# A change to a kernel

A Trainium2 kernel in raw Bass. Each change is traced through the code before it is run; then its result is given, and at the end why.

## The inputs

From the reference program:

~~~python
D_MODEL = 1024
BATCH = 1
SEQ = 512
DEPTH = 2
HEAD_DIM = 64
N_HEADS = D_MODEL // HEAD_DIM
SB_HEADS = N_HEADS // 2
NSA_HEADS = N_HEADS - SB_HEADS
NSA_KV_GROUPS = 2
FOX_HEADS = N_HEADS
CMP_LEN = 32
CMP_STRIDE = 16
SEL_LEN = 64
SEL_TOP = 16
WINDOW = 512
N_BRANCH = 3
Q_BLOCK = 128
ROPE_THETA = 500000.0
ROT_DIM = HEAD_DIM // 4
D_FF = 256 * ((8 * D_MODEL // 3 + 255) // 256)
CONV_WIDTH = 3
NORM_EPS = 1e-6
N_EVEN = (DEPTH + 1) // 2
N_ODD = DEPTH // 2
SB_W = SB_HEADS * HEAD_DIM
NSA_QW = NSA_HEADS * HEAD_DIM
NSA_KVW = NSA_KV_GROUPS * HEAD_DIM
EVEN_SPLITS = (SB_W, SB_W, SB_W, NSA_QW) + (NSA_KVW,) * 6 + (NSA_HEADS * N_BRANCH,)
EVEN_IN = sum(EVEN_SPLITS)
FOX_W = FOX_HEADS * HEAD_DIM
ODD_SPLITS = (FOX_W, FOX_W, FOX_W, FOX_HEADS)
ODD_IN = sum(ODD_SPLITS)
N_ATT_HEADS = 8
ATT_W = N_ATT_HEADS * HEAD_DIM
N_IDX_HEADS = 4
IDX_DIM = HEAD_DIM
INDEX_TOPK_MAX = 256
D_SSM = D_MODEL
SSM_HEAD_DIM = 64
N_SSM_HEADS = D_SSM // SSM_HEAD_DIM
N_GROUPS = 2
def setup_inputs(seed=0):
    out = dict(first_inputs(seed))
    for name, value in second_inputs(seed + 1).items():
        if name != "x":
            out[name + "_2"] = value
    return out
def setup_inputs(seed=0):
    import zlib
    import numpy as np
    out = dict(_drawn_inputs(seed))
    spreads = {}
    factors = {'attn_norm': 3.016,
     'ev_cmp_pos_k': 8.0,
     'ffn_conv_b': 3.983,
     'final_norm': 2.742,
     'b_ada_2': 2.801,
     'norm_g_2': 3.016,
     'conv_b_2': 8.0,
     'd_skip_2': 3.855,
     'ssm_norm_g_2': 4.88}
    for name, (base, spread) in spreads.items():
        noise = np.random.default_rng([zlib.crc32(name.encode()), seed]).standard_normal(out[name].shape)
        drawn = base * np.exp(spread * noise) if base else spread * noise
        out[name] = jnp.asarray(drawn.astype(out[name].dtype))
    for name, factor in factors.items():
        out[name] = (out[name] * factor).astype(out[name].dtype)
    return out
~~~

## The kernel

This version passes the check below. Parts that the changes do not touch are left out, as marked.

~~~python
from collections import namedtuple
from contextlib import ExitStack
import numpy as np
import concourse.bass as bass
from concourse import mybir
F32 = mybir.dt.float32
F32R = mybir.dt.float32r
BF16 = mybir.dt.bfloat16
ALU = mybir.AluOpType
ACT = mybir.ActivationFunctionType
AX = mybir.AxisListType
P = 128
D = 1024
KD = D // P
SEQ = 512
NT = SEQ // P
DH = 64
# ... lines 18 to 199 left out
        for _ in steps:
            pass
def spread(*counts):
    return [i for _, i in sorted(((step + 0.5) / n, i) for i, n in enumerate(counts) for step in range(n))]
# ... lines 204 to 242 left out
    def mark(self, key=None, n=1):
        self.count += n
        assert key is None or key not in self.at, key
        self.at[key] = self.count
        return self.sem, n
# ... lines 248 to 254 left out
    def take(self, pe, key, pool=ALL_BANKS):
        n = self.turn.get(pool, 0)
        self.turn[pool] = n + 1
        place = pool[n % len(pool)]
        if place in self.last:
            name, count = self.known["drained"][self.last[place]] if self.known else (next(iter(self.signals)), 1)
            pe.wait_ge(self.signals[name].sem, count)
        self.last[place] = key
        self.at[key] = place
        return self.places[place]
    def __getitem__(self, key):
        return self.places[self.known["at"][key] if self.known else 0]
    def drain(self, key, name):
        self.drained[key] = (name, self.signals[name].count)
SIGNALS = ["bank_filled", "act_made", "dve_made", "pool_made"]
def build(nc, ins, out, known=None, final=False):
# ... lines 271 to 278 left out
    with ExitStack() as ctx:
# ... lines 280 to 298 left out
        signals = {name: Signal(ctx.enter_context(nc.semaphore(name)), known and known["signals"][name], final)
                   for name in SIGNALS}
        filled, act_made, dve_made, pool_made = (signals[n] for n in SIGNALS)
        places = dict(enumerate(psum))
        places[NBANK] = last_bank
        banks = Banks(places, signals, known)
# ... lines 305 to 320 left out
        def cstb(name):
            o, w = CB[name]
            return cb[:, o:o + w]
# ... lines 324 to 326 left out
        class Area:
            def __init__(self, base=0):
                self.at = base
            def take(self, *shape):
                n = int(np.prod(shape))
                a = arena[:, self.at:min(self.at + n, ARENA)]
                self.at += n
                assert self.at <= ARENA, self.at
                if len(shape) == 2:
                    a = a.rearrange("p (a b) -> p a b", a=shape[0])
                elif len(shape) == 3:
                    a = a.rearrange("p (a b c) -> p a b c", a=shape[0], b=shape[1])
                return a
# ... lines 340 to 346 left out
            def take16(self, n):
                a = arena[:, self.at:self.at + n // 2].bitcast(BF16)
                self.at += n // 2
                return a
# ... lines 351 to 353 left out
        def mm(pe, *args, done=None, ends=None, **kw):
            i = pe.matmul(*args, **kw)
            if done is not None:
                i.then_inc(*filled.mark(done))
                if ends is not None:
                    filled.at["panel", ends] = filled.count
            elif ends is not None:
                i.then_inc(*filled.mark(("panel", ends)))
            return i
# ... lines 363 to 369 left out
        def tile_of(pe):
# ... lines 371 to 374 left out
            if kinds[panel] == "split":
                if j == 0:
                    pe.wait_ge(*(pool_made if panel in lo_on_pool else dve_made)["w_lo", panel])
# ... lines 378 to 407 left out
        def keep_up(eng, who, key, ahead=PARTS - 1):
# ... lines 409 to 412 left out
            while split_at[who] <= min(upto, len(splits) - 1):
# ... lines 414 to 425 left out
                elif (who == "pool") == (p in lo_on_pool):
                    eng.wait_ge(*act_made["w_hi", p])
                    eng.tensor_tensor(wparts[:, slot, 1, :, :], ring[:, p % RAW, :, :],
                                      wparts[:, slot, 0, :, :].bitcast(F32), ALU.subtract)\
                       .then_inc(*(pool_made if who == "pool" else dve_made).mark(("w_lo", p)))
# ... lines 431 to 454 left out
        def act_square(act, key, src, k, ring, waits, scale=1.0, depth=4):
            for w in waits:
                act.wait_ge(*w)
            if k >= depth:
                act.wait_ge(*pool_made[key, "sum", max(1, k - depth)])
            act.activation(ring[:, k % depth, :], src[:, k, :], ACT.Square, scale=scale)\
               .then_inc(*act_made.mark((key, "sq", k)))
        def pool_sum(pool, key, dst, ring, k, depth=4):
# ... lines 463 to 465 left out
            if k > 1:
                pool.wait_ge(*pool_made[key, "sum", k - 1])
            pool.tensor_tensor(dst, ring[:, 0, :] if k == 1 else dst, ring[:, k % depth, :], ALU.add)\
                .then_inc(*pool_made.mark((key, "sum", k)))
        def pe_by_token(pe, key, sums, weight, last):
            pe.wait_ge(*pool_made["means"])
            pe.wait_ge(*pool_made[last])
# ... lines 473 to 476 left out
        def dve_inverse(dve, key, r):
            dve.wait_ge(*filled[key, "ms"])
            dve.tensor_scalar(r, banks[key, "ms"][:, 0:NT], EPS, None, ALU.add).then_inc(*dve_made.mark((key, "eps")))
# ... lines 480 to 518 left out
        def shifted_norm(key, gain, shift, free, sums=None):
# ... lines 520 to 555 left out
        def softmax_maps(key, maps, Pb, PT, mx, sm, ready, two=ALL_BANKS, out=ALL_BANKS, dve_every=2):
# ... lines 557 to 619 left out
            def dve_part(dve):
                for i in range(M + 3):
# ... lines 622 to 645 left out
                    if i >= 3:
# ... lines 647 to 651 left out
                        if m["add"] is not None:
                            dve.wait_ge(*m["add"])
                            dve.scalar_tensor_tensor(out=m["out"], in0=o, scalar=sm(j), in1=m["out"], op0=ALU.mult,
                                                     op1=ALU.add).then_inc(*dve_made.mark((key, "out", j)))
# ... lines 656 to 661 left out
        def turned(key, src, dst, n, waits, free=()):
# ... lines 663 to 707 left out
        def project(items, ready, rtmp, vt, table=None, vt_free=None, pool=ALL_BANKS, norm=None, first=False, summed=False):
# ... lines 709 to 749 left out
            def drained(eng, i):
# ... lines 751 to 765 left out
                if norm is None:
                    eng.activation(dst, src, ACT.Copy, scale=it.get("scale", 1.0)).then_inc(*made.mark(mark))
                else:
                    r = rstd[0:src.shape[0], norm.slot, :]
                    eng.scalar_tensor_tensor(out=dst, in0=src, scalar=it.get("scale", 1.0), in1=r, op0=ALU.mult,
                                             op1=ALU.mult).then_inc(*made.mark(mark))
# ... lines 772 to 878 left out
        def act_conv_start(act, key, n, cv, src, w, b):
            act.activation(cv, src, ACT.Identity, bias=b, scale=w).then_inc(*act_made.mark((key, "tap", n)))
# ... lines 881 to 889 left out
        def rope_parts(key, n, dst, table, width=SEQ, pool=ALL_BANKS, made=act_made):
# ... lines 891 to 896 left out
            def dve_part(dve, tmp):
# ... lines 898 to 903 left out
                dve.tensor_tensor(dst, dst, tmp, ALU.add).then_inc(*dve_made.mark((key, "roped", n)))
# ... lines 905 to 926 left out
        def pool_means(pool):
            pool.memset(mean_of[:, 0:1], 1.0 / D).then_inc(*pool_made.mark("mean_d"))
            pool.memset(mean_of[:, 1:2], 2.0 / D).then_inc(*pool_made.mark("means"))
# ... lines 930 to 952 left out
        def dve_x(dve):
# ... lines 954 to 958 left out
            dve.tensor_scalar(r, mean0, EPS, None, ALU.add).then_inc(*dve_made.mark(("h0", "eps")))
# ... lines 960 to 986 left out
        B = Area(A.at)
# ... lines 988 to 990 left out
        B = Area(A.at)
# ... lines 992 to 1093 left out
        def act_cmp(act):
            for qt in range(NT):
                act.wait_ge(*dve_made["csub", qt, 1])
                act.activation(cpx, cpx, ACT.Exp).then_inc(*act_made.mark(("cexp", qt)))
# ... lines 1098 to 1109 left out
        def dve_cmp(dve):
            for qt in range(NT):
# ... lines 1112 to 1130 left out
                dve.tensor_reduce(den, by_head(cpx), AX.X, ALU.add).then_inc(*dve_made.mark(("cden", qt)))
# ... lines 1132 to 1134 left out
                dve.tensor_tensor(den, den, dzero, ALU.add).then_inc(*dve_made.mark(("cd1", qt)))
# ... lines 1136 to 1194 left out
        for b in range(2):
            for qt in range(NT):
                for h in range(8):
# ... lines 1198 to 1200 left out
                    maps.append(dict(
# ... lines 1202 to 1208 left out
                        add=dve_made["cout", qt] if b == 0 else dve_made["nsa", "out", qt * 8 + h]))
# ... lines 1210 to 1216 left out
        def pe_sb(pe):
# ... lines 1218 to 1228 left out
            def sums(h, kt):
# ... lines 1230 to 1234 left out
                if not last:
# ... lines 1236 to 1238 left out
                    if not both:
                        pe.wait_ge(*pool_made["later", h, kt])
# ... lines 1241 to 1261 left out
        def act_sb(act):
            def head(h, kt):
# ... lines 1264 to 1268 left out
                act.activation(za[kt], za[kt], ACT.Exp, scale=-1.0).then_inc(*act_made.mark(("z2", h, kt)))
            def weights(h, kt):
# ... lines 1271 to 1273 left out
                act.activation(aa[kt], from_kt(banks["z", h, kt], kt), ACT.Exp).then_inc(*act_made.mark(("a", h, kt)))
# ... lines 1275 to 1313 left out
        def pool_sb(pool):
            for step in range(SB * STEPS + 4):
                h, r = divmod(step, STEPS)
                if h < SB and r == 4:
# ... lines 1318 to 1321 left out
                    pool.tensor_tensor(later1, sp[2][:, P:2 * P], sp[3], ALU.add).then_inc(*pool_made.mark(("later", h, 1)))
                    pool.wait_ge(*dve_made["sp", h, 1])
                    pool.tensor_tensor(later0[:, 0:P], sp[1][:, P:2 * P], sp[2][:, 0:P], ALU.add)\
                        .then_inc(*pool_made.mark(("later0", h)))
                    pool.wait_ge(*pool_made["later", h, 1])
                    pool.tensor_tensor(later0[:, P:2 * P], sp[1][:, 2 * P:3 * P], later1, ALU.add)\
                        .then_inc(*pool_made.mark(("later", h, 0)))
# ... lines 1329 to 1348 left out
        def ffn(layer, norm, nxt, arena_free):
            key = f"f{layer}"
            scale = rstd[:, norm.slot, :]
# ... lines 1352 to 1498 left out
        def act_f(act):
# ... lines 1500 to 1502 left out
            act.activation(lf[0:16, :], lf[0:16, :], ACT.Exp, scale=-1.0).then_inc(*act_made.mark("f2"))
# ... lines 1504 to 1596 left out
        def dve_xn(dve):
# ... lines 1598 to 1603 left out
            dve.tensor_scalar(r2, r2, EPS, None, ALU.add).then_inc(*dve_made.mark("ms2+"))
# ... lines 1605 to 1613 left out
        def pool_y(pool, k):
# ... lines 1615 to 1617 left out
            pool.tensor_tensor(xT[:, k, :], xT[:, k, :], rstd[:, 0, :], ALU.mult).then_inc(*pool_made.mark(("xn", "r", k)))
            pool.wait_ge(*pool_made["xn", "r", k])
            pool.tensor_scalar(xT[:, k, :], xT[:, k, :], col("final_norm", 0, k), None, ALU.mult)\
                .then_inc(*pool_made.mark(("xn", "y", k)))
        then(pe=pe_xn, act=act_xn, dve=dve_xn)
        ROPE32 = ("perm32", rot[:, 0, :], rot[:, 1, :])
        def block2(l, nxt, hfree, arena_free):
# ... lines 1625 to 1635 left out
            xbc = A.take(12, SEQ)
# ... lines 1637 to 1639 left out
            mask = A.take16(3 * SEQ)
# ... lines 1641 to 1649 left out
            PT = A.take(3, SEQ)
# ... lines 1651 to 1653 left out
            def act_vdw(act):
                act.wait_ge(*filled[K + "vdw", 0])
                bank = banks[K + "vdw", 0]
                act.activation(vt_wi[0:4, :], bank[96:100, :], ACT.Copy, scale=0.5).then_inc(*act_made.mark((K + "wi", "T", 0)))
                act.activation(vt_v[0:DH, :], bank[0:DH, :], ACT.Copy).then_inc(*act_made.mark((K + "v", "T", 0)))
            def dve_vdw(dve):
                dve.wait_ge(*filled[K + "vdw", 0])
                dve.wait_ge(*act_made[K + "v", "T", 0])
                dve.tensor_scalar(dts[0:16, 0, :], banks[K + "vdw", 0][DH:DH + 16, :], dtb, None, ALU.add)\
# ... lines 1663 to 1678 left out
            later = [item(K + "q", n, "rope", q[:, n, :], scale=SCALE) for n in range(4)]
# ... lines 1680 to 1684 left out
            def conv(chunks, silu_now, pool=ALL_BANKS):
                def pe_conv(pe):
                    for n in chunks:
                        linear = pe_linear_steps(pe, K + "xbc", n, hT, KD, None, pool)
                        for _ in range(3):
                            next(linear, None)
                            yield
                def silu(act, n):
                    act.wait_ge(*dve_made[K + "xbc", "taps", n, 2])
                    act.activation(xbc[:, n, :], xbc[:, n, :], ACT.Silu).then_inc(*act_made.mark((K + "xbc", "silu", n)))
                def act_conv(act):
                    for i, n in enumerate(chunks):
                        keep_up(act, "act", (K + "xbc", n))
# ... lines 1698 to 1701 left out
                        act_bank(act, (K + "xbc", n))
                        act_conv_start(act, K + "xbc", n, xbc[:, n, :], banks[K + "xbc", n][:, :], xw(3, n),
# ... lines 1704 to 1707 left out
                def dve_conv(dve):
                    for n in chunks:
                        keep_up(dve, "dve", (K + "xbc", n))
                        yield
                        yield
                        dve_conv_taps(dve, K + "xbc", n, xbc[:, n, :], banks[K + "xbc", n][:, :],
                                      [xw(2, n), xw(1, n), xw(0, n)])
                        banks.drain((K + "xbc", n), "dve_made")
                        yield
                def pool_conv(pool):
                    for n in chunks:
                        keep_up(pool, "pool", (K + "xbc", n))
# ... lines 1720 to 1723 left out
            def late_silu(act):
                for n in CONVS[EARLY:]:
                    act.wait_ge(*dve_made[K + "xbc", "taps", n, 2])
                    act.activation(xbc[:, n, :], xbc[:, n, :], ACT.Silu).then_inc(*act_made.mark((K + "xbc", "silu", n)))
# ... lines 1728 to 1731 left out
            def act_dt(act):
# ... lines 1733 to 1736 left out
                act.activation(t, t, ACT.Exp, scale=-1.0).then_inc(*act_made.mark(K + "d2"))
                act.wait_ge(*act_made[K + "d2"])
                act.activation(t, t, ACT.Ln, bias=1.0).then_inc(*act_made.mark(K + "d3"))
                act.activation(small[0:16, 160:161], col("a_log", l, 0, 16), ACT.Exp)\
                   .then_inc(*act_made.mark(K + "ea"))
                for t in range(NT):
                    s = slice(t * P, (t + 1) * P)
                    act.wait_ge(*dve_made[K + "acs", t])
                    act.activation(dts[0:16, 2, s], dts[0:16, 3, s], ACT.Exp, scale=-1.0,
                                   bias=dts[0:16, 3, t * P + P - 1:t * P + P]).then_inc(*act_made.mark((K + "ds", t)))
            def dve_dt_sums(dve):
                dt, t, acs = dts[0:16, 0, :], dts[0:16, 1, :], dts[0:16, 3, :]
                dve.wait_ge(*act_made[K + "ea"])
                dve.scalar_tensor_tensor(out=dt, in0=dt, scalar=0.0, in1=t, op0=ALU.max, op1=ALU.add)\
# ... lines 1751 to 1755 left out
                for c in range(NT):
                    s = slice(c * P, (c + 1) * P)
                    dve.tensor_tensor_scan(acs[:, s], cst("ones")[0:16, :], t[:, s], 0.0, ALU.mult, ALU.add)\
                       .then_inc(*dve_made.mark((K + "acs", c)))
            def pe_index(pe):
                pe.wait_ge(*dve_made[K + "kki", "roped", 0])
                pe.wait_ge(*act_made[K + "ki low"])
                for qt in range(1, NT):
                    W = (qt + 1) * P
                    for h in range(4):
                        r = slice(DH * (h % 2), DH * (h % 2) + DH)
                        bank = banks.take(pe, (K + "ix", qt, h), POOLS[1])
                        mm(pe, bank[:, 0:W], lhsT=qi[r, h // 2, qt * P:W], rhs=ki_of[h % 2][:, 0:W], start=True, stop=True,
                           done=(K + "ix", qt, h))
                        yield
            def act_index(act):
                for qt in range(1, NT):
                    W = (qt + 1) * P
                    for h in range(4):
# ... lines 1775 to 1778 left out
                        act.activation(relu[:, i % 2, 0:W], banks[K + "ix", qt, h][:, 0:W], ACT.Relu, scale=SCALE)\
# ... lines 1780 to 1782 left out
            def dve_index(dve):
                dve.wait_ge(*dve_made[K + "wi", "turned", 0])
                for qt in range(1, NT):
                    W = (qt + 1) * P
                    sc = score[:, qt - 1, 0:W]
                    for h in range(4):
# ... lines 1789 to 1793 left out
                        else:
                            dve.wait_ge(*dve_made[K + "sc", qt, h - 1])
                            j = dve.scalar_tensor_tensor(out=sc, in0=relu[:, i % 2, 0:W], scalar=w, in1=sc,
                                                         op0=ALU.mult, op1=ALU.add)
                        j.then_inc(*dve_made.mark((K + "sc", qt, h)))
                        yield
            def dve_top(dve):
                dve.wait_ge(*dve_made[K + "sc", NT - 1, 3])
                for qt in range(1, NT):
                    W = (qt + 1) * P
                    sc = score[:, qt - 1, 0:W]
                    dve.wait_ge(*pool_made[K + "adm", qt])
# ... lines 1806 to 1817 left out
            def pool_index(pool):
                for qt in range(1, NT):
                    for h in range(4):
                        if h == 3:
                            d = score[:, qt - 1, qt * P:(qt + 1) * P]
                            pool.wait_ge(*dve_made[K + "sc", qt, 3])
                            pool.affine_select(out=d, in_=d, compare_op=ALU.is_ge, fill=NEG, base=0,
                                               pattern=[[-1, P]], channel_multiplier=1)\
                                .then_inc(*pool_made.mark((K + "adm", qt)))
                        yield
            maps = []
            for qt in range(NT):
                for h in range(8):
                    r = slice(DH * (h % 2), DH * (h % 2) + DH)
                    W = (qt + 1) * P
                    if qt == 0:
                        ms = [(identb, cstb("causal"), 0, ())]
                    else:
                        ms = [(identb, mask[:, (qt - 1) * SEQ:(qt - 1) * SEQ + W], 0, (dve_made[K + "mask", qt],))]
                    maps.append(dict(qk=[(q[r, h // 2, qt * P:W], k_of[h % 2][:, 0:W])], width=W, masks=ms,
                                     v=lambda t: v[:, t, :], out=onat[:, qt, h * DH:(h + 1) * DH],
                                     gate=None, add=None))
            dsa = softmax_maps(K + "dsa", maps, Pb, PT, lambda i: small_cols(32, i), lambda i: small_cols(36, i, 6),
                               [dve_made[K + "v", "turned", 0], act_made[K + "k high"]], *POOLS[1:], dve_every=DSA_EVERY)
            bn = hv[:, 0:2, :].rearrange("p a (t w) -> p (a t) w", t=2)
            cbt = hv[:, 2:4, :]
            natd = rstd[:, 0, 0:192].rearrange("p (a t c) -> p a t c", a=3, t=NT)
            lastd = rstd[:, 0, 192:256].rearrange("p (a t) -> p a t", a=16)
            acs3 = rstd[:, 1, 0:256].bitcast(BF16)
            mid = rstd[0:16, 1, 256:512].bitcast(BF16)
            cd = small[:, 168:232].rearrange("p (h t) -> p h t", h=16)
            def pe_before(pe):
# ... lines 1850 to 1860 left out
                mm(pe, bank[:, 0:16 * NT], lhsT=cst("ones")[0:16, 0:P], rhs=lastd[0:16, :, :].rearrange("p a b -> p (a b)"),
                   start=True, stop=True, done=(K + "last", 0))
                yield
                for g in range(2):
                    pe.wait_ge(*act_made[K + "xbc", "silu", 8 + g])
                    pe.wait_ge(*act_made[K + "xbc", "silu", 10 + g])
                    bank = banks.take(pe, (K + "cb", g), POOLS[0])
                    for t in range(NT):
                        s = slice(t * P, (t + 1) * P)
                        mm(pe, bank[:, s], lhsT=xbc[:, 8 + g, s], rhs=xbc[:, 10 + g, s], start=True, stop=True,
# ... lines 1871 to 1873 left out
                    for t in range(NT):
                        s = slice(t * P, (t + 1) * P)
                        tp(pe, bank[:, s], xbc[:, 8 + g, s], ident, done=(K + "bn", g) if t == NT - 1 else None)
                    yield
            def act_before(act):
                acs, left = dts[0:16, 3, :], dts[0:16, 1, :]
                act.wait_ge(*pool_made[K + "zero"])
                act.activation(acs3[0:16, :], acs, ACT.Copy).then_inc(*act_made.mark((K + "part", 1)))
                yield
                act.wait_ge(*pool_made[K + "left", 0])
                act.activation(mid, left, ACT.Copy).then_inc(*act_made.mark((K + "part", 2)))
                act.activation(acs3[32:48, :], left, ACT.Copy).then_inc(*act_made.mark((K + "part", 3)))
                act.wait_ge(*filled[K + "last", 0])
                act.activation(cd.rearrange("p a b -> p (a b)"), banks[K + "last", 0][:, 0:16 * NT], ACT.Exp)\
# ... lines 1888 to 1890 left out
                act.wait_ge(*pool_made[K + "left", 1])
                act.activation(acs3[64:80, :], left, ACT.Copy).then_inc(*act_made.mark(K + "acs3"))
                act.wait_ge(*dve_made[K + "sc", NT - 1, 3])
                for g in range(2):
                    act.wait_ge(*filled[K + "cb", g])
                    act.activation(cbt[:, g, :], banks[K + "cb", g][:, :], ACT.Copy)\
# ... lines 1897 to 1905 left out
            def dve_before(dve):
                if l == 0:
                    dve.wait_ge(*pool_made["xn", "y", KD - 1])
                last = dts[0:16, 3, P - 1:SEQ:P].rearrange("p (a t) -> p a t", a=1).to_broadcast([16, 16, NT])
                dve.tensor_tensor(lastd[0:16, :, :], last,
                                  ident[0:16, 0:16].rearrange("p (h c) -> p h c", c=1).to_broadcast([16, 16, NT]),
# ... lines 1912 to 1918 left out
            def pool_before(pool):
# ... lines 1920 to 1922 left out
                pool.memset(acs3[0:96, :], 0.0).then_inc(*pool_made.mark(K + "zero"))
                pool.wait_ge(*act_made[K + "part", 1])
                pool.tensor_tensor(left, acs, acs3[0:16, :], ALU.subtract).then_inc(*pool_made.mark((K + "left", 0)))
                yield
                pool.wait_ge(*act_made[K + "part", 3])
                pool.tensor_tensor(left, left, mid, ALU.subtract).then_inc(*pool_made.mark((K + "left", 1)))
                yield
            def gates():
                def pe_gates(pe):
                    for n in range(4):
                        linear = pe_linear_steps(pe, K + "ga", n, hT, KD, None, POOLS[0])
                        for _ in range(3):
# ... lines 1935 to 1946 left out
                def dve_gates(dve):
                    for n in range(4):
                        keep_up(dve, "dve", (K + "ga", n))
                        for _ in range(3):
                            yield
                def pool_gates(pool):
                    for n in range(4):
                        keep_up(pool, "pool", (K + "ga", n))
                        for _ in range(3):
# ... lines 1956 to 1966 left out
            def pool_queries(pool):
                for i, _ in enumerate(queries_pool(pool)):
# ... lines 1969 to 1974 left out
            strands = (
                one_after_the_other(queries,
                                    (one_step(act_dt), one_step(lambda pe: None), one_step(dve_dt_sums)),
                                    early, woven(spread(3 * (12 - EARLY), 6), late, before), gates(), (late_silu,)),
                one_after_the_other((act_index, pe_index, dve_index, pool_index), (None, None, dve_top)),
                dsa)
            index_steps, rounds = 4 * (NT - 1), TOPK // 8
            first = 3 * len(later) + 2 + 3 * EARLY - index_steps
            order = [1, 0] * index_steps + spread(first, rounds)
            order += spread(3 * 5 + 4, rounds, 8) + spread(3 * 4 + 2, rounds, 8) + spread(3 * 2 + 1, 0, 19)
            then(alternate(order, *strands))
            def pe_ot(pe):
                pe.wait_ge(*dve_made[K + "dsa", "out", 31])
# ... lines 1988 to 1992 left out
            def dve_ot(dve):
                for k in range(4):
                    dve.wait_ge(*act_made[K + "ga", "silu", k])
                    dve.wait_ge(*filled[K + "ot", k])
                    dve.tensor_tensor(oT[:, k, :], oT[:, k, :], banks[K + "ot", k][:, :], ALU.mult)\
                       .then_inc(*dve_made.mark((K + "ot", k)))
                    banks.drain((K + "ot", k), "dve_made")
            then(pe=pe_ot, dve=dve_ot)
            A = Area(work)
# ... lines 2002 to 2008 stand in the diff
                for n in range(KD):
                    pe.wait_ge(*act_made[K + "xbc", "silu", n])
                for t in range(NT):
                    for half in range(2):
                        bank = banks.take(pe, (K + "xt", t, half))
                        for j in range(4):
                            tp(pe, bank[:, j * P:(j + 1) * P], xbc[:, half * 4 + j, t * P:(t + 1) * P], ident,
                               done=(K + "xt", t, half) if j == 3 else None)
                for g in range(2):
                    pe.wait_ge(*act_made[K + "bn", g])
                for t in range(NT - 1):
                    if t < FIRST:
                        pe_linear(pe, K + "z", t, hT, KD, None)
                    for g in range(2):
                        pe.wait_ge(*dve_made[K + "xds", t, g])
# ... lines 2024 to 2033 stand in the diff
                    for t in range(NT):
                        mm(pe, bank[:, t * P:(t + 1) * P], lhsT=acs3[0:96, t * P:(t + 1) * P],
                           rhs=cstb("sel")[0:96, h:h + 1].to_broadcast([96, P]), start=False, stop=False)
# ... lines 2037 to 2081 stand in the diff
                return natd[:, row, t, 8 * g:8 * g + 8].rearrange("p (h c) -> p h c", c=1).to_broadcast([P, 8, DH])
            def dve_ssd(dve):
                keep_up(dve, "dve", (K + "z", 0))
                for t in range(NT):
                    for g in range(2):
                        dve.wait_ge(*filled[K + "xt", t, g])
                        d = xd[:, t, g * 512:(g + 1) * 512].rearrange("p (h c) -> p h c", h=8)
                        dve.tensor_tensor(d, banks[K + "xt", t, g][:, :].rearrange("p (h c) -> p h c", h=8),
                                          heads_of(None, t, g, 0), ALU.mult).then_inc(*dve_made.mark((K + "xd", t, g)))
                        banks.drain((K + "xt", t, g), "dve_made")
                for t in range(NT - 1):
                    if t < FIRST:
                        keep_up(dve, "dve", (K + "z", t))
                    for g in range(2):
                        d = xd[:, t, g * 512:(g + 1) * 512].rearrange("p (h c) -> p h c", h=8)
                        dve.wait_ge(*dve_made[K + "xd", t, g])
                        if t:
                            dve.wait_ge(*filled[K + "st", t - 1, g])
                        dve.tensor_tensor(xds[:, g, :].rearrange("p (h c) -> p h c", h=8), d, heads_of(None, t, g, 2),
                                          ALU.mult).then_inc(*dve_made.mark((K + "xds", t, g)))
                    for g in range(2):
                        dst = st[:, t, g * 512:(g + 1) * 512]
                        bank = banks[K + "st", t, g][:, :]
                        if t == 0:
                            dve.wait_ge(*filled[K + "st", t, g])
                            dve.tensor_copy(dst, bank).then_inc(*dve_made.mark((K + "st", t, g)))
                        else:
                            dve.wait_ge(*act_made[K + "cd"])
                            dve.wait_ge(*dve_made[K + "st", t - 1, g])
                            prev = st[:, t - 1, g * 512:(g + 1) * 512].rearrange("p (h c) -> p h c", h=8)
                            decay = cd[:, 8 * g:8 * g + 8, t:t + 1].to_broadcast([P, 8, DH])
                            dve.tensor_tensor(dst.rearrange("p (h c) -> p h c", h=8), prev, decay, ALU.mult)\
                               .then_inc(*dve_made.mark((K + "std", t, g)))
                            dve.wait_ge(*dve_made[K + "std", t, g])
                            dve.wait_ge(*filled[K + "st", t, g])
                            dve.tensor_tensor(dst, dst, bank, ALU.add).then_inc(*dve_made.mark((K + "st", t, g)))
                        banks.drain((K + "st", t, g), "dve_made")
                for g in range(2):
# ... lines 2120 to 2126 stand in the diff
                        if c:
# ... lines 2128 to 2145 stand in the diff
            mg = A.take_r(2, KD, SEQ)
            sq2 = Area().take(KD, SEQ)
            ys_hi = Area(xbc_at).take_r(KD, SEQ)
            ys_lo = Area().take_r(KD, SEQ)
            oa = Area(xbc_at + KD * SEQ).take_r(4, SEQ), Area(oT_at).take_r(4, SEQ)
            gn = K + "gn"
            def pe_group(pe, g):
                pe_by_token(pe, (gn, g), rstd[:, g, :], 1, (gn, "sum", 4 * g + 3))
            def pe_spread(pe, g):
                pe_all_partitions(pe, (gn, g), rstd[:, g, :], (NBANK,))
# ... lines 2156 to 2160 left out
            def pool_gate(pool):
                for k in range(KD):
# ... lines 2163 to 2165 left out
                    if j > 1:
                        pool.wait_ge(*pool_made[gn, "sum", k - 1])
                    if j:
                        pool.tensor_tensor(dst, sq2[:, k - 1, :] if j == 1 else dst, sq2[:, k, :], ALU.add)\
                            .then_inc(*pool_made.mark((gn, "sum", k)))
            def act_gate(act):
                act.wait_ge(*filled[K + "y", KD - 1])
                for i in range(KD):
                    if i >= 3:
                        act_bank(act, (K + "z", i))
                        act.wait_ge(*dve_made[K + "gated", i - 3])
                    src = sil[:, i % 3, :] if i < FIRST else banks[K + "z", i][:, :]
                    act.activation(sil[:, i % 3, :], src, ACT.Silu).then_inc(*act_made.mark((K + "sil", i)))
                    if i >= FIRST:
                        banks.drain((K + "z", i), "act_made")
                    if i < 4:
                        act_hi(act, oa[0][:, i, :], oT[:, i, :], (K + "oa", i))
                    act.wait_ge(*dve_made[K + "gated", i])
                    act.activation(sq2[:, i, :], xbc[:, i, :], ACT.Square).then_inc(*act_made.mark((K + "gn", "sq", i)))
            def dve_gate(dve):
                dve.wait_ge(*filled[K + "y", KD - 1])
# ... lines 2187 to 2193 stand in the diff
                        dve_lo(dve, oa[0][:, i, :], oa[1][:, i, :], oT[:, i, :], (K + "oa", i))
            then(pe=pe_gate, act=act_gate, dve=dve_gate, pool=pool_gate)
            AHEAD = {0: "ya", 4: "gla"}
            def root_of(g):
                return roots[:, NT * g:NT * g + NT]
            def act_gn(act):
                for k in range(KD):
                    if k in AHEAD:
                        keep_up(act, "act", (K + AHEAD[k], 0))
                    if k == 0:
# ... lines 2204 to 2207 left out
            def dve_gn(dve):
                for k in range(KD):
# ... lines 2210 to 2219 left out
                    dve.scalar_tensor_tensor(out=hv[:, k % 4, :], in0=xbc[:, k, :], scalar=col("ssm_g", l, k),
# ... lines 2221 to 2242 left out
            def act_merge(act):
                for n in range(0, KD, 2):
                    for m in (n, n + 1):
                        keep_up(act, "act", (K + "ya", m))
                    for m in (n, n + 1):
# ... lines 2248 to 2255 left out
                        act.wait_ge(*pool_made[K + "mg", m])
                        act_hi(act, mg[:, 0, m, :], sg[:, m % 2, 0, :], (K + "mg", m))
            def dve_merge(dve):
                for n in range(0, KD, 2):
                    for m in (n, n + 1):
                        keep_up(dve, "dve", (K + "ya", m))
                    for m in (n, n + 1):
# ... lines 2263 to 2269 left out
                        dve.wait_ge(*pool_made[K + "mg", m])
                        dve_lo(dve, mg[:, 0, m, :], mg[:, 1, m, :], sg[:, m % 2, 0, :], (K + "mg", m))
            def pool_merge(pool):
                for n in range(KD):
                    for j in range(2):
                        pool.wait_ge(*dve_made[K + "tg", n, j])
                    pool.tensor_tensor(sg[:, n % 2, 0, :], sg[:, n % 2, 0, :], sg[:, n % 2, 1, :], ALU.add)\
                        .then_inc(*pool_made.mark((K + "mg", n)))
# ... lines 2278 to 2285 left out
        y_nat = A.take(NT, D)
        r_fin = roots[:, 0:NT]
        LAST = slice((KD - 1) * P, D)
        def pe_out(pe):
# ... lines 2290 to 2299 left out
            for key, src, made in (("first", rstd[:, 0, :], pool_made["fin", "sum", KD - 2]),
# ... lines 2301 to 2303 left out
                for t in range(NT):
                    mm(pe, bank[:, t:t + 1], lhsT=src[:, t * P:(t + 1) * P], rhs=mean_of[:, 0:1], start=True, stop=True,
                       done=(key, "ms") if t == NT - 1 else None)
            turn(KD - 1)
        def act_out(act):
            for n in range(KD):
                keep_up(act, "act", ("L1out", n))
                act_square(act, "fin", xT, n, hv, [dve_made["L1out", "x", n]])
                act.activation(xg[:, n, :], xT[:, n, :], ACT.Copy, scale=col("final_g", 0, n))\
# ... lines 2313 to 2316 left out
            for t in range(2):
                act.activation(y_nat[:, t, 0:LAST.start], y_nat[:, t, 0:LAST.start], ACT.Copy, scale=r_fin[:, t:t + 1])\
                   .then_inc(*act_made.mark(("y", t)))
        def dve_out(dve):
            def keep(n):
                dve.wait_ge(*filled["back", n])
                dve.tensor_copy(y_nat[:, :, n * P:(n + 1) * P], banks["back", n][:, :].rearrange("p (t c) -> p t c", t=NT))\
                   .then_inc(*dve_made.mark(("back", n)))
                banks.drain(("back", n), "dve_made")
            for n in range(KD):
                dve_bank(dve, ("L1out", n))
                x = xT[:, n, :]
                dve.scalar_tensor_tensor(out=x, in0=banks["L1out", n][:, :], scalar=mod[:, 40 + n:41 + n], in1=x,
                                         op0=ALU.mult, op1=ALU.add).then_inc(*dve_made.mark(("L1out", "x", n)))
# ... lines 2331 to 2335 left out
            dve.tensor_scalar(first, banks["first", "ms"][:, 0:NT], EPS, None, ALU.add).then_inc(*dve_made.mark("first"))
# ... lines 2337 to 2339 left out
            dve.tensor_tensor(r_fin, first, banks["fin", "ms"][:, 0:NT], ALU.add).then_inc(*dve_made.mark(("fin", "eps")))
# ... lines 2341 to 2345 left out
            dve.tensor_tensor(y_nat[:, :, LAST], banks["back", KD - 1][:, :].rearrange("p (t c) -> p t c", t=NT),
                              r_fin.rearrange("p (t c) -> p t c", c=1).to_broadcast([P, NT, P]), ALU.mult)\
# ... lines 2348 to 2360 left out
        def _(sp):
            for t in range(NT):
                sp.dma_start(x_nat[:, t, :], x_in[t * P:(t + 1) * P, :]).then_inc(x_landed[t], 16)
            for i in range(n_panels):
                if i >= RAW:
                    old = i - RAW
                    kind = kinds[old]
                    lo_made = pool_made if old in lo_on_pool else dve_made
# ... lines 2369 to 2383 left out
        def _(act):
# ... lines 2385 to 2389 left out
        def _(pe):
# ... lines 2391 to 2393 left out
        def _(dve):
# ... lines 2395 to 2397 left out
        def _(pool):
# ... lines 2399 to 2403 left out
def pack_stream(inputs):
# ... lines 2405 to 2407 left out
    for t, (name, layer, row, cols) in enumerate(tiles):
# ... lines 2409 to 2413 left out
        elif cols[-1] - cols[0] == len(cols) - 1:
# ... lines 2415 to 2447 left out
def kernel(**inputs):
# ... lines 2449 to 2455 left out
    def program(known, final=False):
# ... lines 2457 to 2459 left out
        out = nc.dram_tensor("out_dram", (SEQ, D), F32, kind="ExternalOutput").ap()
        return nc, build(nc, ins, out, known, final)
    _, known = program(None)
    _, known = program(known)
    nc, _ = program(known, final=True)
    r = run(nc, [{n + "_dram": a for n, a in arrays.items()}], core_ids=[0])
    return np.asarray(r.results[0]["out_dram"]).reshape(1, SEQ, D)
~~~

## The check

Each version is built for the chip and then run in the instruction-level simulator with its race detector on. The run must end, and the outputs must be finite and agree with the reference within bounds. A version can fail by a data race, a semaphore race, a deadlock, NaN or inf, wrong values, a read of memory that it has not written, or a refusal by the build. The simulator fills memory that was never written with NaN and refuses most reads of bytes that still belong to an earlier tile.

## Change 1, to the kernel above

~~~diff
--- before.py
+++ after.py
@@ -2002,7 +2002,8 @@
             xd = A.take(NT, D)
             st = A.take(3, D)
             B = Area()
-            xds, eb, dg, ce = (B.take(2, SEQ) for _ in range(4))
+            eb, dg = B.take(2, SEQ), B.take(4, SEQ)
+            xds = dg[:, 2:4, :]
             sil = Area(gate_at).take(3, SEQ)
             FIRST = 3
             def pe_ssd(pe):
@@ -2024,10 +2025,12 @@
                         bank = banks.take(pe, (K + "st", t, g))
                         mm(pe, bank[:, :], lhsT=bn[:, t, g * P:(g + 1) * P], rhs=xds[:, g, :], start=True, stop=True,
                            done=(K + "st", t, g))
+                def spread_pair(c):
+                    bank = banks.take(pe, (K + "bc", c))
+                    pair = cstb("selneg")[0:96, 2 * c:2 * c + 2].rearrange("p (h w) -> p h w", w=1)
+                    mm(pe, bank[:, :], lhsT=pair.to_broadcast([96, 2, DH]), rhs=acs3[0:96, :],
+                       start=True, stop=True, done=(K + "bc", c))
                 def spread(h):
-                    bank = banks.take(pe, (K + "bc", h))
-                    mm(pe, bank[:, :], lhsT=cstb("selneg")[0:96, h:h + 1].to_broadcast([96, P]), rhs=acs3[0:96, :],
-                       start=True, stop=True, done=(K + "bc", h))
                     bank = banks.take(pe, (K + "seg", h))
                     mm(pe, bank[:, :], lhsT=cstb("selneg")[0:96, h:h + 1].to_broadcast([96, P]), rhs=acs3[0:96, :],
                        start=True, stop=False)
@@ -2037,45 +2040,49 @@
                         mm(pe, bank[:, t * P:(t + 1) * P], lhsT=identb, rhs=cstb("later"), start=False, stop=t == NT - 1,
                            done=(K + "seg", h) if t == NT - 1 else None)
                 pe.wait_ge(*act_made[K + "acs3"])
-                spread(0)
-                spread(1)
-                pe.wait_ge(*dve_made[K + "st", NT - 2, 1])
                 for c in range(KD):
-                    heads = 2 * c, 2 * c + 1
+                    if c == 0:
+                        spread_pair(0)
+                        spread(0)
+                        spread(1)
+                        pe.wait_ge(*dve_made[K + "st", NT - 2, 1])
+                    if c + 1 < KD:
+                        spread_pair(c + 1)
+                        spread(2 * c + 2)
+                        spread(2 * c + 3)
+                    bank = banks.take(pe, (K + "yo", c))
+                    for t in range(1, NT):
+                        s = slice(t * P, (t + 1) * P)
+                        mm(pe, bank[:, s], lhsT=st[:, t - 1, c * P:(c + 1) * P], rhs=xbc[:, 10 + c // 4, s], start=True,
+                           stop=True, done=(K + "yo", c) if t == NT - 1 else None)
                     bank = banks.take(pe, (K + "y", c))
-                    for h in heads:
+                    for h in (2 * c, 2 * c + 1):
+                        r = slice(DH * (h % 2), DH * (h % 2) + DH)
                         pe.wait_ge(*dve_made[K + "g", h])
-                        pe.wait_ge(*pool_made[K + "ce", h])
-                    for t in range(NT):
-                        s = slice(t * P, (t + 1) * P)
-                        for h in heads:
-                            r = slice(DH * (h % 2), DH * (h % 2) + DH)
-                            mm(pe, bank[r, s], lhsT=xd[:, t, h * DH:(h + 1) * DH], rhs=dg[:, h % 2, s], start=True,
-                               stop=(t == 0), skip_group_check=True)
-                        for h in heads if t else ():
-                            r = slice(DH * (h % 2), DH * (h % 2) + DH)
-                            mm(pe, bank[r, s], lhsT=st[:, t - 1, h * DH:(h + 1) * DH], rhs=ce[:, h % 2, s],
-                               start=False, stop=True, skip_group_check=True,
+                        for t in range(NT):
+                            s = slice(t * P, (t + 1) * P)
+                            mm(pe, bank[r, s], lhsT=xd[:, t, h * DH:(h + 1) * DH], rhs=dg[:, h % 4, s], start=True, stop=True,
                                done=(K + "y", c) if t == NT - 1 and h % 2 else None)
-                    for h in (2 * c + 2, 2 * c + 3):
-                        if h < 16:
-                            spread(h)
             def act_ssd(act):
                 for n in range(FIRST):
                     act_bank(act, (K + "z", n))
                     act.activation(sil[:, n, :], banks[K + "z", n][:, :], ACT.Copy).then_inc(*act_made.mark((K + "z raw", n)))
                     banks.drain((K + "z", n), "act_made")
                 for h in range(16):
-                    act.wait_ge(*filled[K + "bc", h])
-                    if h >= 2:
-                        act.wait_ge(*pool_made[K + "ce", h - 2])
-                    act.activation(eb[:, h % 2, :], banks[K + "bc", h][:, :], ACT.Exp, scale=-1.0)\
-                       .then_inc(*act_made.mark((K + "eb", h)))
-                    banks.drain((K + "bc", h), "act_made")
+                    c = h // 2
+                    if h % 2 == 0:
+                        act.wait_ge(*filled[K + "bc", c])
+                        if c >= 2:
+                            act.wait_ge(*pool_made[K + "y", c - 2])
+                        act.activation(eb[:, c % 2, P:SEQ], banks[K + "bc", c][:, P:SEQ], ACT.Exp, scale=-1.0)\
+                           .then_inc(*act_made.mark((K + "eb", c)))
+                        banks.drain((K + "bc", c), "act_made")
                     act.wait_ge(*filled[K + "seg", h])
-                    if h >= 2:
-                        act.wait_ge(*filled[K + "y", (h - 2) // 2])
-                    act.activation(dg[:, h % 2, :], banks[K + "seg", h][:, :], ACT.Exp, scale=-1.0)\
+                    if h >= 4:
+                        act.wait_ge(*filled[K + "y", c - 2])
+                    elif h >= 2:
+                        act.wait_ge(*filled[K + "st", NT - 2, 1])
+                    act.activation(dg[:, h % 4, :], banks[K + "seg", h][:, :], ACT.Exp, scale=-1.0)\
                        .then_inc(*act_made.mark((K + "dg", h)))
                     banks.drain((K + "seg", h), "act_made")
             def heads_of(a, t, g, row):
@@ -2120,7 +2127,7 @@
                     dve.wait_ge(*act_made[K + "cb", g])
                 for h in range(16):
                     dve.wait_ge(*act_made[K + "dg", h])
-                    dve.tensor_tensor(dg[:, h % 2, :], dg[:, h % 2, :], cbt[:, h // 8, :], ALU.mult)\
+                    dve.tensor_tensor(dg[:, h % 4, :], dg[:, h % 4, :], cbt[:, h // 8, :], ALU.mult)\
                        .then_inc(*dve_made.mark((K + "g", h)))
                     if h % 2:
                         c = h // 2
@@ -2128,18 +2135,21 @@
                             drain_y(dve, c - 1)
                 drain_y(dve, KD - 1)
             def drain_y(dve, c):
+                dve.wait_ge(*filled[K + "yo", c])
+                dve.wait_ge(*act_made[K + "eb", c])
+                dve.tensor_tensor(eb[:, c % 2, P:SEQ], banks[K + "yo", c][:, P:SEQ], eb[:, c % 2, P:SEQ], ALU.mult)\
+                   .then_inc(*dve_made.mark((K + "yo", c)))
+                banks.drain((K + "yo", c), "dve_made")
                 dve.wait_ge(*filled[K + "y", c])
                 dve.scalar_tensor_tensor(out=xbc[:, c, :], in0=xbc[:, c, :], scalar=col("d_skip", l, c),
                                          in1=banks[K + "y", c][:, :], op0=ALU.mult, op1=ALU.add)\
-                   .then_inc(*dve_made.mark((K + "y", c)))
+                   .then_inc(*dve_made.mark((K + "yd", c)))
                 banks.drain((K + "y", c), "dve_made")
             def pool_ssd(pool):
-                for h in range(16):
-                    pool.wait_ge(*act_made[K + "eb", h])
-                    if h >= 2:
-                        pool.wait_ge(*filled[K + "y", (h - 2) // 2])
-                    pool.tensor_tensor(ce[:, h % 2, :], eb[:, h % 2, :], xbc[:, 10 + h // 8, :], ALU.mult)\
-                       .then_inc(*pool_made.mark((K + "ce", h)))
+                for c in range(KD):
+                    pool.wait_ge(*dve_made[K + "yd", c])
+                    pool.tensor_tensor(xbc[:, c, P:SEQ], xbc[:, c, P:SEQ], eb[:, c % 2, P:SEQ], ALU.add)\
+                        .then_inc(*pool_made.mark((K + "y", c)))
             then(pe=pe_ssd, act=act_ssd, dve=dve_ssd, pool=pool_ssd)
             A = Area(gate_at)
             sg = A.take(2, 2, SEQ)
@@ -2187,7 +2197,7 @@
                 for i in range(KD):
                     keep_up(dve, "dve", (K + "z", i))
                     dve.wait_ge(*act_made[K + "sil", i])
-                    dve.wait_ge(*dve_made[K + "y", i])
+                    dve.wait_ge(*pool_made[K + "y", i])
                     d = xbc[:, i, :]
                     dve.tensor_tensor(d, d, sil[:, i % 3, :], ALU.mult).then_inc(*dve_made.mark((K + "gated", i)))
                     if i < 4:
~~~

### Trace

1. The hunks, in order.
 - Areas: `xds, eb, dg, ce` (two rows each) become `eb` (two rows), `dg` (four rows) and `xds = dg[:, 2:4, :]`, all from `B = Area()`.
 - PE spreads: `spread_pair(c)` fills bank key `"bc", c` with two heads. `spread(h)` keeps only `"seg", h`.
 - PE main loop: new key `"yo", c` holds the state product. `"y", c` holds only the `xd`/`dg` product. The `pool_made["ce", h]` wait goes.
 - ACT: `eb` is made per pair in slot c % 2, columns 128 to 511, waiting on `pool_made["y", c - 2]`. `dg` uses slot h % 4.
 - DVE: the `dg` product uses h % 4. `drain_y` gains `"yo"`, and its old mark becomes `"yd"`.
 - Pool: the `ce` loop becomes `xbc += eb`, mark `pool_made["y", c]`.
 - `dve_gate` waits on `pool_made["y", i]`.

2. Area layout, in elements. `Area()` has base 0 and SEQ = 512. Before: xds 0:1024, eb 1024:2048, dg 2048:3072, ce 3072:4096. After: eb 0:1024, dg 1024:3072, with xds at 2048:3072. The total falls from 4096 to 3072, so space is no concern. The bytes of each name moved, so the users on both sides of this phase need a look (steps 3 and 9).

3. Are the moved first writes safe against earlier phases? DVE writes xds after `dve_made["xd", t, g]`, hence after `filled["xt", ...]`, which PE issues after the silu waits and after `pe_ot` waited on `"dsa", "out", 31`. ACT's first eb write waits on `filled["bc", 0]`, later in PE order. The printed waits put both behind the attention phase.

4. Does dg overwrite xds early? h = 0 and 1 write slots 0 and 1, not xds. h = 2 and 3 write slots 2 and 3 and wait on `filled[K + "st", NT - 2, 1]`, i.e. st(2,1), the last matmul reading xds. Matmuls complete in program order, as the Trainium skill's tensor engine page states, so st(2,0) is finished too. Closed.

5. The dg ring. h = 4 (c = 2, slot 0) waits on `filled["y", 0]`, marked on the matmul with h = 1, t = 3, the last reader of slots 0 and 1. h = 7 (slot 3) waits on y(1). h = 15 (slot 3) waits on y(5), whose heads were 10 and 11. DVE's in-place product waits on `act_made["dg", h]`, and PE waits on `dve_made["g", h]` before reading. Closed.

6. Values and operands of the new matmuls.
 - `pair` is [96, 2, 1] broadcast to [96, 2, 64], 128 stationary columns: head 2c on output rows 0 to 63, head 2c + 1 on rows 64 to 127. This matches the layout of `xbc[:, c]`.
 - Within one head the decay depends on the output column only, so multiplying after the product with `xbc[:, 10 + c // 4, s]` equals multiplying C beforehand. h // 8 for h = 2c is c // 4.
 - `"yo"` writes columns 128:512 and DVE reads exactly `P:SEQ`; the block t = 0 has no state term. Pool adds the same columns.
 - In `"y"` every matmul is a whole group, `start=True, stop=True`. Clearing bits in the bank leaves data, and nothing accumulates afterwards.
 - DVE's `"yo"` product has one PSUM input and one SBUF input; Pool touches SBUF only. Legal.

7. Can the bank rotation cycle? Taking order is bc0, seg0, seg1, bc1, seg2, seg3, yo0, y0, bc2, seg4, seg5, yo1, y1, bc3. The bank count is not printed; with seven, y0 waits on bc0, drained by ACT; bc3 waits on yo0, drained by `drain_y(0)` after g(3). g(3) needs seg3, already issued, and `drain_y(0)` needs yo0 and y0, both issued. seg7 waits on bc2, whose ACT read waits on `pool_made["y", 0]`, which waits on `"yd", 0`: also reachable. At a middle trip, y(2) needs g(4) and g(5), which follow `drain_y(0)` only. No cycle appears.

8. The eb ring inside the phase. ACT fills slot c % 2; DVE waits on `act_made["eb", c]` and multiplies in place; Pool waits on `dve_made["yd", c]`, the later DVE instruction in a FIFO engine, so `"yo"` is done. ACT's refill at c = 2 waits on `pool_made["y", 0]`; at c = 7 it waits on `pool_made["y", 5]`. Inside the phase the slots are guarded. At the end, Pool's reads for c = 6 (eb slot 0, elements 0:512) and c = 7 (slot 1, elements 512:1024) have no ACT refill behind them. Who writes those bytes next?

9. The next user is `sq2 = Area().take(KD, SEQ)`, again base 0: sq2[0] is 0:512 and sq2[1] is 512:1024, exactly the two eb slots. The writer is ACT: `act.wait_ge(*dve_made[K + "gated", i])`, then `act.activation(sq2[:, i, :], xbc[:, i, :], ACT.Square)`.
 - For i = 0, ACT has waited on `filled["y", 7]` and `gated 0`.
 - `gated 0` follows `drain_y(7)` on DVE and waits on `act_made["sil", 0]` and `pool_made["y", 0]`, only the first Pool sum.
 - ACT's own last Pool wait is `pool_made["y", 5]`.
 So nothing puts Pool's sum 6, which reads 0:512, before ACT's write of sq2[0]. Likewise sq2[1] waits on `gated 1`, which waits on Pool sum 1; Pool's sum 7 reads 512:1024 and starts only after `"yd", 7`.

10. Could another edge close it? For i = 0 and 1, `act_bank` is skipped (`if i >= 3`), and src is `sil`. `act_hi` works on `oa` and `oT`. `keep_up(dve, "dve", (K + "z", i))` for panels 0 to 2 was already called in `dve_ssd` because `t < FIRST`. The body of `keep_up` is left out, but a repeated call for these panels gives no printed edge from Pool's sums 6 and 7. `pool_gate` comes after those sums on Pool and orders only Pool. In the old code Pool's eb reads were covered: PE waited on `pool_made["ce", h]` before y(7), and ACT waited on `filled["y", 7]`. The diff removes that wait and leaves no substitute for sq2.

11. How near in time? After `"yd", 7`, DVE may start gated 0 while Pool starts sum 7, or still runs sum 6. One DVE product later ACT may write sq2[0], and another later sq2[1]. An actual overlap depends on timing, but the missing order exists on every schedule and a detector based on ordering reports it.

12. The remaining hunk: `dve_gate` waits on `pool_made["y", i]` before rewriting `xbc[:, i]`, so xbc itself is ordered for DVE and then ACT. Pool's xbc rows 0 to 7 do not meet the PE reads of rows 8 to 11. Closed.

13. Weighing: the ring reuse, arithmetic, legality and bank order hold as far as printed. The fault is the overlap of the relocated eb with sq2, where Pool's reads for c = 6 and 7 are unordered with ACT's writes of sq2[0] and sq2[1]. No earlier fault was found. The forecast is a data race reported between Pool and ACT on arena elements 0:1024.

Verdict before the run: it fails with a data race (chance of passing: 10 in 100).

### Result

The version was refused by the build.

~~~text
AssertionError: matmul: the stationary operand (lhsT) lowers to [[1056, 96], [1, 2], [0, 64]], which must be a [K, M] pattern with exactly one free dimension (got 3 dims including the partition dim); slice or rearrange lhsT so its free dims merge (the compiler back end: "RHS AP can only have one free dimension")
  line 2402, in _: finish(part(pe))
  line 2045, in pe_ssd: spread_pair(0)
  line 2031, in spread_pair: mm(pe, bank[:, :], lhsT=pair.to_broadcast([96, 2, DH]), rhs=acs3[0:96, :],
  line 355, in mm: i = pe.matmul(*args, **kw)
~~~

## Trying a fix

The build says that `lhsT` lowers to [[1056, 96], [1, 2], [0, 64]]: 96 partitions, two `selneg` columns one element apart, each repeated 64 times. A stationary operand may have one free dimension, and steps 1 and 0 cannot merge. Change 1 introduced this in `spread_pair`, with `pair.to_broadcast([96, 2, DH])`; step 6 counted 128 columns but missed the rule. The repair must fill partitions 0 to 63 from head 2c and 64 to 127 from head 2c + 1. Two matmuls do so, each with one column broadcast to [96, DH]; the second carries `done`. No other printed stationary operand has this form. Step 9's separate fault is mended too: ACT's writes of `sq2` rows 0 and 1 must follow Pool's last reads of `eb`, so `act_gate` waits on `pool_made[K + "y", KD - 1]`.

~~~diff
--- before.py
+++ after.py
@@ -2028,7 +2028,8 @@
                 def spread_pair(c):
                     bank = banks.take(pe, (K + "bc", c))
-                    pair = cstb("selneg")[0:96, 2 * c:2 * c + 2].rearrange("p (h w) -> p h w", w=1)
-                    mm(pe, bank[:, :], lhsT=pair.to_broadcast([96, 2, DH]), rhs=acs3[0:96, :],
-                       start=True, stop=True, done=(K + "bc", c))
+                    for h in (2 * c, 2 * c + 1):
+                        r = slice(DH * (h % 2), DH * (h % 2) + DH)
+                        mm(pe, bank[r, :], lhsT=cstb("selneg")[0:96, h:h + 1].to_broadcast([96, DH]), rhs=acs3[0:96, :],
+                           start=True, stop=True, done=(K + "bc", c) if h % 2 else None)
                 def spread(h):
                     bank = banks.take(pe, (K + "seg", h))
@@ -2181,4 +2182,5 @@
             def act_gate(act):
                 act.wait_ge(*filled[K + "y", KD - 1])
+                act.wait_ge(*pool_made[K + "y", KD - 1])
                 for i in range(KD):
                     if i >= 3:
~~~

Each new operand has one free dimension of 64 columns, and the two outputs lie in separate quadrants, so neither clears the other's bits. The completion of the second matmul covers the first. The added ACT wait orders both `eb` slots before `sq2`; Pool's last sum needs only `drain_y(7)`, which does not need `act_gate`, so no cycle follows. The remaining risk is a left-out user of the moved areas or of the renamed mark, since the build stopped before testing them. Chance of passing: 77 in 100.

The patched version passed the check.

The run confirms that the two one-column operands pass the build and that the patched version passes the check; it was not run on a chip. The patch cures the fault and keeps change 1's paired bank, at two matmuls per pair. The added wait was not tested alone. It is wider than needed: it could stand before ACT's `Square` at i = 0 for sum `KD - 2` and at i = 1 for sum `KD - 1`. Where it stands, it also holds back the `Silu` and `act_hi` of i = 0, which gives up their overlap with Pool's last sums.

## Why change 1 failed

Two free dimensions of an access pattern, each with a count above 1, merge only where the outer step equals the inner step times the inner count. The inner product here is 0, so the outer step of 1 rules a merge out. That `lhsT` may have only one free dimension comes from the message. Before the change, `[0:96, h:h + 1].to_broadcast([96, P])` took one column, and its single free dimension of step 0 protected these lines.

On a chip. The build refuses this version, so no program exists and nothing reaches a chip.

The trace in hindsight. Step 6 went wrong. It checked the values and the head layout of `pair` and closed legality for DVE and Pool only, as though the right number of elements made a stationary operand. Writing out steps and counts beside those of the one-column broadcast that it replaced would have shown the difference.

The missing order that steps 8 to 11 name was never run in the failing version, so no run confirms or refutes the race. By the printed waits it stands, and the patched version closes it before the first write of `sq2`. Step 13's claim that legality holds "as far as printed" is false, since the operand is illegal. Its search for an earlier fault missed this one, and the verdict of a data race named the wrong failure, because the build refusal comes first.

To carry over. When a change gives a matmul a new broadcast or rearranged stationary operand, write its steps and counts and check that the free dimensions merge into one; the right element count and values do not make it legal.
